# A change to a kernel

A Trainium2 kernel in Tile. Each change is traced through the code before it is run; then its result is given, and at the end why.

## The inputs

From the reference program:

~~~python
D_MODEL = 1024
BATCH = 1
SEQ = 512
DEPTH = 1
HEAD_DIM = 64
ATTN_SCALE = HEAD_DIM ** -0.5
SWA_Q_HEADS = 8
SWA_KV_HEADS = 2
SWA_GROUP = SWA_Q_HEADS // SWA_KV_HEADS
SWA_WINDOW = 128
SWA_BLOCK = 128
MOBA_HEADS = 8
MOBA_BLOCK = 256
MOBA_TOPK = 3
MOBA_Q_CHUNK = 32
NUM_BUCKETS = 32
MAX_EXACT = NUM_BUCKETS // 2
MAX_DISTANCE = 2048
N_ATTN_HEADS = SWA_Q_HEADS + MOBA_HEADS
SWA_Q_W = SWA_Q_HEADS * HEAD_DIM
SWA_KV_W = SWA_KV_HEADS * HEAD_DIM
MOBA_W = MOBA_HEADS * HEAD_DIM
N_BRANCHES = 2
IN_WIDTHS = (SWA_Q_W, SWA_KV_W, SWA_KV_W, MOBA_W, MOBA_W, MOBA_W, D_MODEL, D_MODEL)
IN_TOTAL = SWA_Q_W + 2 * SWA_KV_W + 3 * MOBA_W + N_BRANCHES * D_MODEL
D_FF = 4 * D_MODEL
N_MOD = 6
RMS_EPS = 1e-6
DEPTH_2 = 2
N_EVEN = (DEPTH_2 + 1) // 2
N_ODD = DEPTH_2 // 2
MIX_W = D_MODEL
A_WIDTH = MIX_W // 2
A_GROUPS = 8
A_GDIM = A_WIDTH // A_GROUPS
CHUNK = 128
B_WIDTH = MIX_W // 2
B_HEADS = 8
B_HDIM = B_WIDTH // B_HEADS
QBLOCK = 128
C_HEADS = 4
C_V = MIX_W // C_HEADS
def setup_inputs(seed=0):
    out = dict(first_inputs(seed))
    for name, value in second_inputs(seed + 1).items():
        if name != "x":
            out[name + "_2"] = value
    return out
def setup_inputs(seed=0):
    import zlib
    import numpy as np
    out = dict(_drawn_inputs(seed))
    spreads = {}
    factors = {'norm1_g': 7.591,
     'norm2_g': 2.879,
     'attn_sinks': 64.0,
     'sg_ln_g_2': 4.029,
     'sg_ln_b_2': 8.0,
     'sb_q_norm_g_2': 6.675,
     'sb_k_norm_g_2': 6.704,
     'od_conv_b_2': 8.0,
     'od_i_b_2': 64.0,
     'od_out_norm_g_2': 3.662}
    for name, (base, spread) in spreads.items():
        noise = np.random.default_rng([zlib.crc32(name.encode()), seed]).standard_normal(out[name].shape)
        drawn = base * np.exp(spread * noise) if base else spread * noise
        out[name] = jnp.asarray(drawn.astype(out[name].dtype))
    for name, factor in factors.items():
        out[name] = (out[name] * factor).astype(out[name].dtype)
    return out
~~~

## The kernel

This version passes the check below. Parts that the changes do not touch are left out, as marked.

~~~python
import math
from contextlib import ExitStack
import numpy as np
import concourse.bacc as bacc
import concourse.bass as bass
import concourse.tile as tile
from concourse import mybir
from concourse.bass_utils import run_bass_kernel_spmd
F32 = mybir.dt.float32
F32R = mybir.dt.float32r
I32 = mybir.dt.int32
AF = mybir.ActivationFunctionType
OP = mybir.AluOpType
PSUM = bass.MemoryType.PSUM
DRAM = bass.MemoryType.DRAM
NT = 512
P = 128
HALVES = slice(0, NT // 2), slice(NT // 2, NT)
D = 1024
KT = 8
# ... lines 21 to 28 left out
OFF = 16
# ... lines 30 to 44 left out
class Weave:
    def __init__(self, B):
        self.B, self.t, self.tasks, self.on = B, 0.0, [], False
        self.banks = [0.0] * 3
    def placed(self, ins, out, x):
# ... lines 50 to 53 left out
        for _, c in x.ap[1:]:
# ... lines 55 to 59 left out
    def spawn(self, gen):
        self.tasks.append([gen, 0.0])
    def ready(self):
        for task in self.tasks:
            nb = self.due(task)
            if nb is not None and nb <= self.t:
                return task
        return None
    def due(self, task):
        nb = task[1]() if callable(task[1]) else task[1]
        return None if nb is None else max(nb, self.banks[0])
    def run(self, fill):
        self.on = True
        fill = iter(fill)
        more = True
        while more or self.tasks:
            task = self.ready()
            if task is not None:
# ... lines 78 to 81 left out
            elif more:
# ... lines 83 to 89 left out
        self.on = False
    def skip(self):
        times = [self.due(task) for task in self.tasks]
        self.t = max(self.t, min(v for v in times if v is not None))
class Build:
    def __init__(self, nc, tc, ctx, a, out, dbg=None):
        self.nc, self.tc, self.a, self.out, self.dbg = nc, tc, a, out, dbg
        self.ctx = ctx
        self.weave = Weave(self)
        self.lean = False
        pool = lambda **k: ctx.enter_context(tc.tile_pool(**k))
        self.cn = pool(name="cn", bufs=1)
        self.xp = pool(name="xp", bufs=1)
        self.ap = pool(name="ap", bufs=1)
        self.wp = pool(name="wp", bufs=1)
        self.sm = pool(name="sm", bufs=1)
        self.ps = pool(name="ps", bufs=1, space=PSUM)
        self.dr = pool(name="dr", bufs=1, space=DRAM)
        self.gap(self.sm, 16)
    def gap(self, pool, n):
        self.nc.vector.memset(pool.tile([P, n], F32, name="gap"), 0.0)
    def dump(self, name, ap):
        if self.dbg is not None and name in self.dbg:
            self.nc.sync.dma_start(self.dbg[name], ap)
    def vec(self, name, j=0, n=1):
        o, w = VEC[name]
        return self.vecs[:, o + j:o + j + n]
# ... lines 117 to 140 left out
    def acc(self):
        return self.ps.tile([P, NT], F32, name="acc", bufs=3)
    def pm2(self):
        return self.ps.tile([P, NT], F32, name="pm", bufs=3)
    def pg(self):
        return self.ps.tile([P, NT], F32, name="pg", bufs=1)
    def pmisc(self):
        self.weave.banks = self.weave.banks[1:] + [self.weave.t + BANK]
# ... lines 149 to 166 stand in the diff
        self.weave.placed(self.nc.tensor.matmul(out, w, x, start=start, stop=stop), out, x)
    def tr(self, out, x):
        self.weave.placed(self.nc.tensor.transpose(out, x, self.ident[:x.shape[0], :x.shape[0]]), out, x)
    def mm3(self, acc, wh, wl, xh, xl, start, stop):
        mm = self.mm
        mm(acc, wh, xh, start=start, stop=False)
        mm(acc, wh, xl, start=False, stop=False)
        mm(acc, wl, xh, start=False, stop=stop)
    def gemm_t(self, *args, **kw):
        for _ in self.gemm_t_steps(*args, **kw):
            pass
# ... lines 178 to 189 stand in the diff
            apart = last is not None and ms == [len(srcs) - 1]
            for c in HALVES if apart or (halves and m == 0) else (slice(0, NT),):
                if apart and c.start:
                    accs = [self.acc()]
                if c.start and not apart:
                    lag = (0, 3, 6)
                steps = sorted((i + lag[b], b, i) for i in range(kt) for b in range(len(ms)))
                if late is not None and m == 0:
                    steps = sorted((i >= late, b, i) for i in range(kt) for b in range(len(ms)))
                for _, b, i in steps:
                    k = ks[i]
                    while xs[k] is None:
                        yield "wait"
                    s = slice(k * P, k * P + P)
                    h, l = ws[b]
                    self.mm3(accs[b][:, c], h[:, s], l[:, s], xs[k][0][:, c], xs[k][1][:, c], i == 0, i == kt - 1)
                    yield
                if apart:
                    last(c, accs[0])
            for i, acc in zip(ms, accs):
                if not apart:
                    evac(i, acc)
            m += len(ms)
    def gemm_n_steps(self, srcs, xs, evac):
        accs = [self.acc() for _ in range(3)] + [self.pg()]
        mm = self.mm
        for b in range(4):
            h, l = self.load_w(srcs[b], pool_l=self.lean)
            for i in range(4):
                t = slice(i * P, i * P + P)
                for kk in range(2):
                    k = 2 * b + kk
                    s = slice(kk * NT, kk * NT + NT)
                    xh, xl = xs[k]
                    mm(accs[i], xh[:, t], h[:, s], start=(k == 0), stop=False)
                    mm(accs[i], xl[:, t], h[:, s], start=False, stop=False)
                    mm(accs[i], xh[:, t], l[:, s], start=False, stop=(k == KT - 1))
                    yield
        for i in range(4):
            evac(i, accs[i])
    def act_hl(self, k):
        return (self.ap.tile([P, NT], F32R, name=f"aH{k}"), self.ap.tile([P, NT], F32R, name=f"aL{k}"))
    def split(self, hl, src):
        nc = self.nc
        nc.scalar.activation(hl[0], src, AF.Copy)
        nc.vector.tensor_tensor(hl[1], src, hl[0], op=OP.subtract)
    def rsqrt(self, out, a, eps):
# ... lines 237 to 244 left out
        for _ in range(3):
# ... lines 246 to 248 left out
    def sumsq(self, src, k, tag="ssq", scale=1.0, apart=False):
        nc = self.nc
        if k == 0:
            s = self.sm.tile([P, NT], F32, name=tag, bufs=1)
            nc.scalar.activation(s, src, AF.Square, scale=scale)
            self.cur[tag] = s
        else:
            q = self.sm.tile([P, NT], F32, name="sq", bufs=2)
            nc.scalar.activation(q, src, AF.Square, scale=scale)
            if apart:
                return q
            nc.vector.tensor_tensor(self.cur[tag], self.cur[tag], q, op=OP.add)
    def mean_rows(self, *parts, pool=None):
        ps = (pool or self.pg)()
        for i, q in enumerate(parts):
            self.mm(ps, self.colD.to_broadcast([P, P]), q, start=(i == 0), stop=(i == len(parts) - 1))
        return ps
    def rstd_rows(self, ms, name="R"):
        nc = self.nc
        R = self.sm.tile([P, NT], F32, name=name, bufs=1)
        nc.scalar.activation(R, ms, AF.Ln, bias=self.eps)
        nc.scalar.activation(R, R, AF.Exp, scale=-0.5)
        return R
    def cols_of(self, R, pool=None):
        nc = self.nc
        pc = (pool or self.pg)()
        for i in range(4):
            self.mm(pc[:, i:i + 1], R[0:1, i * P:i * P + P], self.ones[0:1, 0:1], start=True, stop=True)
# ... lines 277 to 279 left out
    def modulate(self, x, k, R, A, shift, hl=None, c=slice(0, NT)):
        nc = self.nc
        h, l = hl or self.act_hl(k)
        t = self.tmp()[:, c]
        nc.vector.scalar_tensor_tensor(t, x[:, c], A[:, k:k + 1], R[:, c], op0=OP.mult, op1=OP.mult)
        b = shift[:, k:k + 1]
        nc.scalar.activation(h[:, c], t, AF.Identity, bias=b)
        nc.vector.scalar_tensor_tensor(l[:, c], t, b, h[:, c].bitcast(F32), op0=OP.add, op1=OP.subtract)
        return h, l
    def split_gain(self, x, k, g):
        nc = self.nc
        h, l = self.act_hl(k)
        nc.scalar.activation(h, x, AF.Copy, scale=g)
        nc.vector.scalar_tensor_tensor(l, x, g, h.bitcast(F32), op0=OP.mult, op1=OP.subtract)
# ... lines 294 to 296 left out
        B = Build(nc, tc, ctx, a, out, dbg)
        B.cur = {}
# ... lines 299 to 301 left out
def block_one(B):
    nc, tc, a = B.nc, B.tc, B.a
    with ExitStack() as st:
        at = st.enter_context(tc.tile_pool(name="at", bufs=1))
        nc.scalar.preload_act_table_set("natural_log_exp_and_others")
        B.tmp = lambda: at.tile([P, NT], F32, name="s2", bufs=16)
        X = []
        for k in range(KT):
            t = B.xp.tile([P, NT], F32, name="X", bufs=8)
# ... lines 311 to 353 left out
                r = B.wp.tile([P, 1024], F32, name="wraw", bufs=4)
# ... lines 355 to 373 left out
        ms = B.pmisc()
        for k in range(KT):
            q = at.tile([P, NT], F32, name="s2", bufs=16)
# ... lines 377 to 382 left out
        R = B.rstd_rows(ms)
# ... lines 384 to 386 left out
        s2 = lambda dt=F32R: at.tile([P, NT], dt, name="s2", bufs=16)
        xt = lambda: B.xp.tile([P, NT], F32R, name="X", bufs=8)
# ... lines 389 to 412 left out
        H = []
        ws = [B.load_w(w_in[m], pool_h=True) for m in range(3)]
# ... lines 415 to 417 left out
        accs = [B.acc() for _ in range(3)] + [B.pg(), B.pout(), B.pmisc()]
# ... lines 419 to 447 left out
        def qk(j):
            hl = []
            def evac(i, acc):
# ... lines 451 to 456 left out
        ms = [None] * 8
# ... lines 458 to 465 left out
        def ev_ya(j, acc):
            ms[j] = B.xp.tile([P, NT], F32, name="X", bufs=8)
# ... lines 468 to 471 left out
        def ev_yb(j, acc):
# ... lines 473 to 475 left out
            hl = (s2(), s2())
            B.split(hl, ms[j])
            MG[j] = hl
        X = []
        def load_x(m):
            t = B.xp.tile([P, NT], F32, name="X", bufs=8)
# ... lines 482 to 484 left out
        def ev_o(m, acc):
# ... lines 486 to 488 left out
            if m == 6:
                end["q"] = B.sm.tile([P, NT], F32, name="sq", bufs=2)
                B.tmp = lambda: at.tile([P, NT], F32, name="gt", bufs=4)
                for c in HALVES:
                    W.spawn(norm2(c))
        end = {"H": [None] * KT, "R": B.sm.tile([P, NT], F32, name="R", bufs=1)}
# ... lines 495 to 509 left out
        def half(c, ks=range(KT)):
            for k in ks:
                end["H"][k] = B.modulate(X[k], k, end["R"], A2, mod[:, 24:32], end["H"][k], c)
        def norm2_end(c, ps):
            R = end["R"][:, c]
# ... lines 515 to 518 left out
        def steps():
# ... lines 520 to 535 left out
            yield from B.gemm_t_steps([a["w_out"][m] for m in range(8)], MG, ev_o, group=3, pool_l=(6, 7),
                                      last=ev_last)
# ... lines 538 to 543 left out
        B.lean = False
# ... lines 545 to 547 left out
        B.X = X
    with ExitStack() as st:
        hp = st.enter_context(tc.tile_pool(name="hp", bufs=1))
        at = hp
        B.tmp = lambda: hp.tile([P, NT], F32, name="hd", bufs=22)
        H = end["H"]
# ... lines 554 to 566 left out
    return bass.AP(tensor=t.tensor, offset=t.offset + P - 1, ap=[t.ap[0], [P, 4], [-1, P]])
# ... lines 568 to 576 left out
    B.strip = B.dr.tile([16, 640], F32, name="strip")
# ... lines 578 to 583 left out
def bias_tile(B, at, h, off, n):
    t = B.strip
    bt = at.tile([P, NT], F32, name="bt", bufs=4)[:, :n]
    src = bass.AP(tensor=t.tensor, offset=t.offset + h * 640 + off, ap=[[1, P], [1, n]])
    B.nc.scalar.dma_start(bt, src)
    return bt
class Attention:
    def __init__(self, B, at):
        self.B, self.at, self.W = B, at, B.weave
        self.free = {"S": 3, "PT": 3}
        self.when, self.pts = {}, {}
        self.start = self.po = 0.0
# ... lines 596 to 604 left out
    def head(self, key, h, b, q, k, strip, spans, qk_banks, pt_banks, times, sink=None):
        B, at, W, free = self.B, self.at, self.W, self.free
# ... lines 607 to 618 left out
        for bank in qk_banks:
# ... lines 620 to 627 left out
            for i in bank:
                n = spans[i][1] - spans[i][0]
                S[i] = big[:, o:o + n]
                nc.vector.tensor_tensor_reduce(out=S[i], in0=scores[i], in1=bias[:, nb - n:], scale=1.0,
                                               scalar=-3e38 if sink is None else sink, op0=OP.add, op1=OP.max,
                                               accum_out=mx[:, i:i + 1])
                o += n
            if bank is not qk_banks[-1]:
                yield W.t
        nc.vector.tensor_scalar(nm, mx, -1.0, None, op0=OP.mult)
        for bank in qk_banks:
            for i in bank:
                nc.scalar.activation(S[i], S[i], AF.Exp, bias=nm[:, i:i + 1], accum_out=sm[:, i:i + 1])
        if sink is not None:
# ... lines 642 to 651 left out
        for bi, bank in enumerate(pt_banks):
            ps, w = B.pmisc(), 0
            for kt in bank:
                qs = [i for i in range(4) if spans[i][0] <= kt * P < spans[i][1]]
                for i in qs:
                    c = kt * P - spans[i][0]
# ... lines 658 to 660 left out
                res[kt] = (pt[:, o + w - n:o + w], qs[0] * P)
            if bi % 2 == 0:
                nc.scalar.activation(pt[:, o:o + w], ps[:, :w], AF.Copy)
# ... lines 664 to 666 left out
            if bank is not pt_banks[-1]:
# ... lines 668 to 670 left out
    def ready(self, kind, j, *needs):
        def f():
# ... lines 673 to 675 left out
            return max([self.po] + [t for _, t in heads] + [self.when[n] for n in needs])
        return f
    def done(self, po, res, j):
        B, at = self.B, self.at
        hl = (at.tile([P, NT], F32R, name="oh", bufs=8), at.tile([P, NT], F32R, name="oh", bufs=8))
        B.split(hl, flip_blocks(po))
        self.free["PT"] += 2
        self.po = self.W.t + 2.0
        yield self.W.t + 1.8
        res[j] = hl
    def swa_pair(self, j, va, res):
        B = self.B
        yield self.ready("a", j, "va")
        po = B.pout()
        for i in range(4):
            for kt in range(max(0, i - 1), i + 1):
                for b in range(2):
                    pt, q0 = self.pts["a", j, b][0][kt]
                    B.mm(po[64 * b:64 * b + 64, i * P:i * P + P], va[:, kt, 64 * b:64 * b + 64],
                         pt[:, i * P - q0:i * P + P - q0], start=(kt == max(0, i - 1)), stop=(kt == i))
        yield from self.done(po, res, j)
    def moba_pair(self, j, vb, res):
        B = self.B
        yield self.ready("b", j, "vb", "wa")
        po = B.pout()
        for kt in range(4):
            for b in range(2):
                h = 2 * j + b
                pt, q0 = self.pts["b", j, b][0][kt]
                B.mm(po[64 * b:64 * b + 64, q0:NT], vb[kt][:, 64 * h:64 * h + 64], pt, start=(kt == 0), stop=(kt == 3))
        yield from self.done(po, res, j)
def mlp(B, hp, w1, w2, H, upd, group=1, pool_l=(), during=None, mid=None, last=None):
    nc = B.nc
    for c in range(4):
        hs = []
        def ev(m, acc):
            r = hp.tile([P, NT], F32, name="rl", bufs=3)
            nc.scalar.activation(r, acc, AF.Relu)
            nc.vector.tensor_tensor(r, r, acc, op=OP.mult)
            hl = (hp.tile([P, NT], F32R, name="hd", bufs=22), hp.tile([P, NT], F32R, name="hd", bufs=22))
            B.split(hl, r)
            hs.append(hl)
        first = dict(group=group, pool_l=pool_l, halves=during is not None) if c == 0 else {}
        for i, _ in enumerate(B.gemm_t_steps([w1[c * 8 + m] for m in range(8)], H, ev, **first)):
            B.weave.on = bool(first) and during is not None and i < 24
            if B.weave.on:
                during(i)
        if mid is not None and c == 0:
            mid()
        B.gemm_t([w2[c * 8 + m] for m in range(8)], hs, lambda m, acc: upd(m, acc, c == 3),
                 last=last if c == 3 else None)
def block_two(B):
    nc, tc, a, X = B.nc, B.tc, B.a, B.X
    with ExitStack() as st:
        ev = st.enter_context(tc.tile_pool(name="ev", bufs=1))
        gg = B.cn.tile([P, 8], F32, name="gg")
# ... lines 732 to 776 stand in the diff
        l = lp.tile([P, w], F32R, name=ln, bufs=bufs)[:, o:o + n]
        self.B.split((h, l), src)
        return h, l
    def weights(self, w, p):
        B, hp, nc = self.B, self.hp, self.B.nc
        r = []
        for b in range(2):
            t = B.wp.tile([P, 1024], F32, name="wraw", bufs=4)
# ... lines 785 to 791 stand in the diff
        add(nc.vector, r[1][:, a], r[1][:, a], r[1][:, b])
        add(nc.vector, eb[:, b], eb[:, a], r[1][:, b])
        v = (hp, "vH", hp, "vL", 3, 1024, 0)
        aw = self.hl(r[1], v)
        add(nc.vector, r[0][:, b], r[0][:, b], eb[:, b])
        eb = self.hl(eb, v)
        c = self.hl(r[0][:, b], (hp, "uH", hp, "uL", 2, 512, 0))
        cut = lambda hl, c: tuple(t[:, c] for t in hl)
        return {1: cut(u, a), 2: cut(u, b), 5: cut(aw, a), 4: cut(aw, b), 7: cut(eb, a), 6: cut(eb, b), 3: c}
    def mm(self, ps, u, q, i):
        s = slice(i * P, i * P + P)
        h, l = u[q]
# ... lines 804 to 869 stand in the diff
            nc.scalar.activation(R2, R2, AF.Exp, scale=-1.0)
        def upd(m, acc, last):
            t = B.sm.tile([P, NT], F32, name="sq", bufs=2)
            nc.vector.tensor_tensor(t, acc, R2, op=OP.mult)
            nc.vector.tensor_tensor(X[m], X[m], t, op=OP.add)
            if last and layer == 0:
                B.sumsq(X[m], m)
                B.dump(f"x4_{m}", X[m])
            if last and layer == 1:
                nc.sync.dma_start(B.out[:, m, :], X[m])
        def end(c, acc):
            t = B.sm.tile([P, NT], F32, name="sq", bufs=2)[:, c]
            nc.vector.tensor_tensor(t, acc[:, c], R2[:, c], op=OP.mult)
            nc.vector.tensor_tensor(X[7][:, c], X[7][:, c], t, op=OP.add)
            nc.sync.dma_start(B.out[:, 7, c], X[7][:, c])
# ... lines 885 to 896 stand in the diff
    nc, a, X = B.nc, B.a, B.X
    w = a["ev_in"]
    s2 = lambda: ev.tile([P, NT], F32, name="s2", bufs=16)
    gqk = B.cn.tile([P, 1], F32, name="gqk")
    nc.vector.tensor_tensor(gqk, B.vec("qg"), B.vec("kg"), op=OP.mult)
    nc.vector.tensor_scalar(gqk, gqk, 0.125, None, op0=OP.mult)
    qs, ks = [None] * 4, [None] * 4
    W = B.weave
    when, row = {}, {}
    def stats():
        l1 = B.sm.tile([P, NT], F32, name="sq", bufs=2)
        m2 = B.sm.tile([P, NT], F32, name="sq", bufs=2)
        R = B.sm.tile([P, NT], F32, name="R", bufs=1)
        er = ev.tile([P, NT], F32, name="er")
        yield W.t + 3.0
        ms = B.mean_rows(B.cur["ssq"], pool=B.pmisc)
        mf = B.mean_rows(B.cur["ssf"], pool=B.pmisc)
        nc.scalar.activation(l1, ms, AF.Ln, bias=B.eps)
        nc.scalar.activation(m2, l1, AF.Exp, scale=-1.0)
# ... lines 916 to 920 left out
        nc.scalar.activation(R, R, AF.Exp, scale=-0.5)
        nc.scalar.activation(l1, l1, AF.Exp, scale=-0.5)
# ... lines 923 to 925 left out
        for k in range(KT):
            nc.vector.scalar_tensor_tensor(X[k], X[k], B.vec("fg", k), l1, op0=OP.mult, op1=OP.mult)
            B.dump(f"xf_{k}", X[k])
    def ev_qk(m, acc):
        t = s2()
        nc.scalar.activation(t, acc, AF.Copy)
        sq = ev.tile([P, NT], F32, name="ge", bufs=3)
        nc.scalar.activation(sq, acc, AF.Square)
        W.spawn(norm_qk(m, t, sq))
    def norm_qk(m, t, sq):
# ... lines 936 to 938 left out
        ps = B.pmisc()
        B.mm(ps, B.cst("hsel"), sq)
# ... lines 941 to 943 left out
        nc.scalar.activation(g, g, AF.Exp, scale=-0.5)
# ... lines 945 to 947 left out
        else:
            nc.vector.tensor_tensor(t, t, g, op=OP.mult)
            ks[j] = t
        when["qk", m] = W.t + 3.5
    vs = []
    def ev_v(i, acc):
        t = s2()
        nc.scalar.activation(t, acc, AF.Copy, scale=row["rc"][:, i:i + 1])
        vs.append(t)
        when["v", i] = W.t + 1.0
    def gelu(t):
        g = ev.tile([P, NT], F32, name="ge", bufs=3)
        c = math.sqrt(2.0 / math.pi)
        nc.scalar.activation(g, t, AF.Square)
# ... lines 962 to 966 left out
        nc.scalar.activation(g, g, AF.Exp, scale=-1.0)
# ... lines 968 to 970 left out
    for t, n in ((lng, "ln_g"), (lnb, "ln_b")):
        s = a[n]
        nc.scalar.dma_start(t, bass.AP(tensor=s.tensor, offset=s.offset, ap=[[0, P], [1, NT]]))
# ... lines 974 to 979 left out
    def ev_vg(i, acc):
        t = s2()
        nc.scalar.activation(t, acc, AF.Copy, scale=row["rc"][:, i:i + 1])
# ... lines 983 to 989 left out
        nc.scalar.activation(rs, rs, AF.Exp, scale=-0.5)
        nc.vector.tensor_scalar(t, t, mv[:, 0:1], rs, op0=OP.subtract, op1=OP.mult)
        nc.gpsimd.tensor_tensor(t, t, lng, op=OP.mult)
        nc.gpsimd.tensor_tensor(t, t, lnb, op=OP.add)
        vg.append(t)
        when["vg"] = W.t + 12.0
    ys, Y = [None] * 8, [None] * 8
    def ev_u(m, acc):
        t = s2()
# ... lines 999 to 1001 left out
    def gate(j, u):
        yield W.t + 7.0
        yield lambda: when.get("vg")
        ps = B.pmisc()
        for n in range(4):
            for b in range(2):
                g = 2 * j + b
                B.mm(ps[64 * b:64 * b + 64, n * P:n * P + P], vg[n][:, 64 * g:64 * g + 64], sgw[:, g, :])
# ... lines 1010 to 1013 left out
        B.dump(f"ya_{j}", u)
        ys[j] = u
        split_y()
    free = {"hl": 2, "z": 3, "start": 0.0}
    def stick_pair(j):
# ... lines 1019 to 1022 left out
        po = B.pout()
        for i in range(4):
            for b in range(2):
                h = 2 * j + b
                A, o = As[b][0], STICK[i]
                B.mm(po[64 * b:64 * b + 64, i * P:NT], vs[i][:, 64 * h:64 * h + 64], A[:, o:o + NT - i * P],
                     start=(i == 0), stop=(i == 3))
        t = ev.tile([P, NT], F32, name="oT", bufs=4)
        nc.scalar.activation(t, po, AF.Copy)
        ys[4 + j] = t
        B.dump(f"yb_{j}", t)
        split_y()
        free["z"] += 2
    def stick_head(j, b, As):
        need = ("qk", 2 * j), ("qk", 2 * j + 1)
        def may():
            if free["hl"] and free["z"] and all(n in when for n in need):
# ... lines 1040 to 1042 left out
        free["hl"] -= 1
        free["z"] -= 1
        r = slice(64 * b, 64 * b + 64)
# ... lines 1046 to 1049 left out
        at = []
        for c in range(3):
            stick_scores(B, ev, qs[j][r], ks[j][r], z, h, l, parts[c])
            at.append(W.t + LAT)
# ... lines 1054 to 1058 left out
        stick_weights(B, z, h, l, parts[2])
        free["hl"] += 1
        As[b] = z, W.t + 2.3
    def split_y():
        for k in range(KT):
            if when.get("H") and ys[k] is not None and Y[k] is None:
                Y[k] = B.act_hl(k)
# ... lines 1066 to 1071 stand in the diff
    def steps():
        yield from B.gemm_t_steps([w[8], w[12], w[9], w[13]], H, ev_qk, group=3)
        for op in ("v", 2, "g", 3):
            if op == "v":
                yield from B.gemm_n_steps([a["ev_v"][b] for b in range(4)], H, ev_v)
            elif op == "g":
                yield from B.gemm_n_steps([a["ev_vg"][b] for b in range(4)], H, ev_vg)
            else:
                j = int(op)
                yield from B.gemm_t_steps([w[8 + j], w[12 + j]], H, lambda m, acc: ev_qk(2 * j + m, acc))
        yield from B.gemm_t_steps([w[m] for m in range(4)], H, ev_u)
        when["H"] = True
        split_y()
        yield from B.gemm_t_steps([a["ev_out"][m] for m in range(8)], Y, ev_o, group=3, ks=(0, 1, 4, 5, 2, 6, 3, 7))
# ... lines 1086 to 1088 left out
    B.lean = True
    W.run(steps())
    B.lean = False
STICK = (0, 512, 1024, 896)
def stick_scores(B, ev, q, k, z, h, l, tiles):
# ... lines 1094 to 1096 left out
    c = slice(o0, o0 + w)
    ps = B.pmisc()
    for i in tiles:
        o = STICK[i] - o0
        B.mm(ps[:, o:o + NT - i * P], k[:, i * P:i * P + P], q[:, i * P:NT])
# ... lines 1102 to 1105 left out
    nc.scalar.activation(z[:, o0 + dg:o0 + w], ps[:, dg:w], AF.Copy)
# ... lines 1107 to 1111 left out
    nc.scalar.activation(h[:, c], e[:, :w], AF.Copy)
    nc.vector.tensor_tensor(l[:, c], e[:, :w], h[:, c], op=OP.subtract)
def stick_weights(B, z, h, l, tiles):
# ... lines 1115 to 1117 left out
    c = slice(o0, o0 + w)
    ps = B.pmisc()
    for i in tiles:
        b, n = STICK[i] - o0, NT - i * P
        for jt in range(i, 4):
            d, oj = (jt - i) * P, STICK[jt]
            wt = B.ntri if jt == i else B.nones
            for s in (h, l):
# ... lines 1126 to 1132 stand in the diff
    def norm():
        yield W.t + 5.0
        nc.scalar.activation(R, B.mean_rows(B.cur["ssq"], pool=B.pmisc), AF.Ln, bias=B.eps)
        nc.scalar.activation(R, R, AF.Exp, scale=-0.5)
        yield W.t + 2.5
        pc = B.pmisc()
        for i in range(4):
            B.mm(pc[:, i:i + 1], R[0:1, i * P:i * P + P], B.ones[0:1, 0:1])
        nc.vector.tensor_copy(rc, pc[:, 0:4])
    w = a["od_in"]
    s2 = lambda: od.tile([P, NT], F32, name="s2", bufs=8)
    rows = od.tile([36, NT], F32, name="grow")
    Fc = od.tile([4, NT], F32, name="Fc")
    rm = od.tile([36, NT], F32, name="rm")
    Mr = od.tile([4, NT], F32, name="Mr")
    cols = od.tile([P, 4, 36], F32, name="gcol")
    mrows = B.dr.tile([4, NT], F32, name="mrows")
    def ev_g(acc):
        nc.vector.tensor_tensor(rows, acc[0:36], R[0:36], op=OP.mult)
        nc.vector.tensor_scalar(rows, rows, B.vec("gateb")[0:36], None, op0=OP.add)
        f = rows[32:36]
        e = od.tile([P, NT], F32, name="th", bufs=2)
# ... lines 1155 to 1157 left out
        nc.vector.scalar_tensor_tensor(Fc, f, 0.0, e[32:36], op0=OP.min, op1=OP.subtract)
        nc.vector.tensor_tensor_scan(Fc, B.ones[0:4, 0:1].to_broadcast([4, NT]), Fc, 0.0, op0=OP.mult, op1=OP.add)
        nc.vector.memset(rm, 0.0)
        nc.vector.tensor_tensor(rm[0:4], rows[0:4], Fc, op=OP.subtract)
        nc.vector.tensor_tensor_scan(Mr, rm[0:4], rm[0:4], 0.0, op0=OP.max, op1=OP.max)
        nc.vector.tensor_tensor(Fc, Fc, Mr, op=OP.add)
        nc.scalar.activation(rm[32:36], Fc, AF.Exp, scale=-1.0)
        yield W.t + 8.0
        ps = B.pmisc()
# ... lines 1167 to 1170 left out
        B.dump("odM", Mr)
    ong = od.tile([P, 8], F32, name="ong5")
    nc.vector.tensor_scalar(ong, B.vec("ong", 0, 8), 0.5, None, op0=OP.mult)
    qc, kc, vv = [None] * 4, [None] * 4, [[None] * 4, [None] * 4]
    def ev_c(m, acc):
        j, isk = m // 2, m % 2
        ch = j + 4 * isk
        p = od.tile([P, NT + 64], F32, name="cp", bufs=2)
        nc.gpsimd.memset(p[:, 0:3], 0.0)
        nc.vector.tensor_tensor(p[:, 3:NT + 3], acc, R, op=OP.mult)
        y = s2()
        nc.scalar.activation(y, p[:, 3:NT + 3], AF.Identity, bias=B.vec("convb", ch), scale=B.vec("convw", 3 * 8 + ch))
        for tap in (2, 1, 0):
            nc.vector.scalar_tensor_tensor(y, p[:, tap:tap + NT], B.vec("convw", tap * 8 + ch), y, op0=OP.mult, op1=OP.add)
        th = od.tile([P, NT], F32, name="th", bufs=2)
        nc.scalar.activation(th, y, AF.Tanh, scale=0.5)
        nc.vector.scalar_tensor_tensor(y, th, 1.0, y, op0=OP.add, op1=OP.mult)
        (kc if isk else qc)[j] = y
    order = []
# ... lines 1190 to 1196 stand in the diff
        yield W.t + 6.0
        pa = B.pmisc()
        for k in range(KT):
            g = slice(32 * (k % 4), 32 * (k % 4) + 32)
            B.mm(pa[g], gw[:, k], B.X[k], start=k < 4, stop=k >= 4)
        part = od.tile([P, NT], F32, name="th", bufs=2)
        nc.scalar.activation(part, pa, AF.Copy)
        yield W.t + 1.5
        pa = B.pmisc()
# ... lines 1206 to 1212 stand in the diff
    def steps():
        yield from B.gemm_t_steps(order, H, ev_c, group=3, pool_l=(0, 1, 3, 4, 5))
        for c in range(2):
            yield from B.gemm_n_steps([a["od_v"][c * 4 + b] for b in range(4)], H, lambda i, acc: ev_v(c, i, acc))
    W.spawn(norm())
    W.spawn(gates())
    W.run(steps())
    cs = 0.25 * 128 ** -0.5
    off = (0, 512, 1024, 896)
# ... lines 1222 to 1232 stand in the diff
            ps = B.pmisc()
            B.mm(ps[:, :n], kc[h][:, i * P:i * P + P], qc[h][:, i * P:], start=True, stop=True)
            nc.vector.scalar_tensor_tensor(wt[:, o:o + n], ps[:, :n], cs, e[:, :n], op0=OP.mult, op1=OP.mult)
        num = od.tile([P, 4, 257], F32, name="num", bufs=2)
        msq = B.sm.tile([P, 4], F32, name="msq", bufs=2)
        for t in range(4):
            ps = B.pmisc()
            for i in range(t + 1):
                o = off[i] + (t - i) * P
                B.mm(ps[:, :257], wt[:, o:o + P], vv[h // 2][i][:, h % 2, :], start=(i == 0), stop=(i == t))
            nc.scalar.activation(num[:, t, :], ps[:, :257], AF.Copy)
            sq = od.tile([P, 256], F32, name="sq", bufs=1)
            nc.scalar.activation(sq, ps[:, :256], AF.Square, accum_out=msq[:, t:t + 1])
# ... lines 1246 to 1251 left out
        nc.vector.scalar_tensor_tensor(q, msq, 1.0 / 256, q, op0=OP.mult, op1=OP.add)
        y = B.sm.tile([P, 4], F32, name="oy", bufs=2)
        B.rsqrt(y, q, 1e-37)
        for t in range(4):
            nc.scalar.activation(num[:, t, :256], num[:, t, :256], AF.Copy, scale=y[:, t:t + 1])
        for f in range(2):
            po = B.pout()
            for t in range(4):
                B.tr(po[:, t * P:t * P + P], num[:, t, f * P:f * P + P])
            Y = od.tile([P, NT], F32, name="yt", bufs=8)
            nc.scalar.activation(Y, po, AF.Copy, scale=ong[:, 2 * h + f:2 * h + f + 1])
            ys.append(Y)
    res = []
    def ev_og(m, acc):
        g = od.tile([P, NT], F32, name="th", bufs=2)
        nc.vector.tensor_tensor(g, acc, R, op=OP.mult)
        tanh = nc.scalar.activation(g, g, AF.Tanh, scale=0.5)
        if m == 7:
# ... lines 1270 to 1276 stand in the diff
    return res
def blk_t(w):
    k, n = w.shape
    kt = min(k // P, KT)
    c = k // (kt * P)
    return np.ascontiguousarray(
        w.reshape(c, kt, P, n // P, P).transpose(0, 3, 2, 1, 4).reshape(c * (n // P), P, kt * P))
# ... lines 1284 to 1316 left out
def layout(ins):
# ... lines 1318 to 1323 left out
    two = lambda v: np.concatenate([v, v]).reshape(P, 1)
    d["vecs"] = np.ascontiguousarray(np.concatenate([
        cols(f["c"], 8), cols(f["ada_b"], 48), cols(f["norm1_g"], 8), cols(f["norm2_g"], 8), cols(f["final_g"], 8),
        cols(f["mix_norm_g_2"], 16), cols(f["mlp_norm_g_2"], 16), two(f["sb_q_norm_g_2"][0]), two(f["sb_k_norm_g_2"][0]),
        cols(f["od_conv_w_2"][0], 32), cols(f["od_conv_b_2"], 8), cols(f["od_out_norm_g_2"], 8),
        np.broadcast_to(f["attn_sinks"], (P, 8)), gateb], axis=1))
    d["x"] = np.ascontiguousarray(f["x"][0].T.reshape(KT, P, NT).transpose(1, 0, 2))
    w = f["ada_w"][0]
    d["ada"] = np.ascontiguousarray(w[:, :2048].reshape(KT, P, 2, 8, P).transpose(3, 1, 0, 2, 4).reshape(8, P, 2048))
# ... lines 1333 to 1340 left out
    d["w1"] = blk_t(f["w_mlp_in"][0])
# ... lines 1342 to 1359 left out
    d["od_gate"] = np.ascontiguousarray(g.reshape(KT, P, 32).transpose(1, 0, 2).reshape(P, 256))
    d["od_out"] = blk_t(f["od_w_out_2"][0])
    return d
def kernel(**inputs):
# ... lines 1364 to 1366 left out
    out = nc.dram_tensor("out", (P, KT, NT), F32, kind="ExternalOutput").ap()
# ... lines 1368 to 1373 left out
~~~

## The check

Each version is built for the chip and then run in the instruction-level simulator with its race detector on. The run must end, and the outputs must be finite and agree with the reference within bounds. A version can fail by a data race, a semaphore race, a deadlock, NaN or inf, wrong values, a read of memory that it has not written, or a refusal by the build. The simulator fills memory that was never written with NaN and refuses most reads of bytes that still belong to an earlier tile. Tile gives a tile its slot at its first write; tiles of one tag take their slots in the order in which the code first writes them, while other ready work may be reordered; a deadlock over slots is found when the kernel is built.

## Change 1, to the kernel above

~~~diff
--- before.py
+++ after.py
@@ -149,18 +149,18 @@
         return self.ps.tile([P, NT], F32, name="pm", bufs=3)
     def pout(self):
         return self.ps.tile([P, NT], F32, name="po", bufs=1)
-    def load_w(self, src, n=1024, pools=None, pool_h=False, pool_l=False):
+    def load_w(self, src, n=1024, pools=None, pool_h=False, pool_l=False, off=0):
         nc = self.nc
         (hp, hn, hb), (lp, ln, lb) = pools or ((self.wp, "wH", 3), (self.wp, "wL", 3))
         r = self.wp.tile([P, 1024], F32, name="wraw", bufs=4)
         nc.sync.dma_start(r[:, :n], src)
         w = 1024 if pools else 1024 + 64
-        h = hp.tile([P, w], F32R, name=hn, bufs=hb)
+        h = hp.tile([P, w], F32R, name=hn, bufs=hb)[:, off:]
         if pool_h:
             nc.gpsimd.tensor_scalar(h[:, :n], r[:, :n], 1.0, 0.0, op0=OP.mult, op1=OP.add)
         else:
             nc.scalar.activation(h[:, :n], r[:, :n], AF.Copy)
-        l = lp.tile([P, w], F32R, name=ln, bufs=lb)
+        l = lp.tile([P, w], F32R, name=ln, bufs=lb)[:, off:]
         (nc.gpsimd if pool_l else nc.vector).tensor_tensor(l[:, :n], r[:, :n], h[:, :n], op=OP.subtract)
         return h, l
     def mm(self, out, w, x, start=True, stop=True):
@@ -178,12 +178,12 @@
     def gemm_n(self, *args):
         for _ in self.gemm_n_steps(*args):
             pass
-    def gemm_t_steps(self, srcs, xs, evac, group=1, kt=KT, pool_l=(), ks=None, halves=False, last=None, late=None):
+    def gemm_t_steps(self, srcs, xs, evac, group=1, kt=KT, pool_l=(), ks=None, halves=False, last=None, late=None, shift=()):
         m = 0
         while m < len(srcs):
             g = group if m == 0 else 1
             ms = list(range(m, min(m + g, len(srcs))))
-            ws = [self.load_w(srcs[i], kt * P, pool_l=i in pool_l or self.lean) for i in ms]
+            ws = [self.load_w(srcs[i], kt * P, pool_l=i in pool_l or self.lean, off=OFF if i in shift else 0) for i in ms]
             accs = [self.acc() for _ in ms]
             lag = (0, 0, 3)
             ks = ks or range(kt)
@@ -732,45 +732,56 @@
         nc.vector.tensor_tensor(gg, B.vec("fg", 0, 8), B.vec("mixg", 0, 8), op=OP.mult)
         H = [B.split_gain(X[k], k, gg[:, k:k + 1]) for k in range(KT)]
         even_mixer(B, ev, H)
-    sq_mlp(B, 0)
+    with ExitStack() as st:
+        sq_mlp(B, 0, st.enter_context(tc.tile_pool(name="yp0", bufs=1)))
+    st1 = ExitStack()
+    yp = st1.enter_context(tc.tile_pool(name="yp1", bufs=1))
     with ExitStack() as st:
         od = st.enter_context(tc.tile_pool(name="od", bufs=1))
         H = [B.split_gain(X[k], k, B.vec("mixg", 8 + k)) for k in range(KT)]
-        Y = odd_mixer(B, od, H)
-        def od_o(m, acc):
-            nc.vector.tensor_tensor(X[m], X[m], acc, op=OP.add)
-            B.sumsq(X[m], m)
-            B.dump(f"x5_{m}", X[m])
-        B.gemm_t([a["od_out"][m] for m in range(8)], Y, od_o, group=3)
-    sq_mlp(B, 1)
+        Y = odd_mixer(B, od, yp, H)
+    def od_o(m, acc):
+        nc.vector.tensor_tensor(X[m], X[m], acc, op=OP.add)
+        B.sumsq(X[m], m)
+        B.dump(f"x5_{m}", X[m])
+    B.gemm_t([a["od_out"][m] for m in range(8)], Y, od_o, group=3)
+    with st1:
+        sq_mlp(B, 1, yp)
 class Pairs:
-    def __init__(self, B, hp, X, gain):
-        self.B, self.hp = B, hp
+    def __init__(self, B, hp, yp, X, w, gain):
+        self.B, self.hp, self.yp = B, hp, yp
         nc = B.nc
+        self.u0 = [B.load_w(w[b], off=OFF) for b in range(2)]
+        g = [hp.tile([P, 4, NT], F32R, name=n) for n in ("gH", "gL")]
+        B.gap(hp, 16)
+        self.t, self.x1, self.x2 = [], [], []
+        for i in range(4):
+            t = hp.tile([P, 1024], F32, name="rl", bufs=4)
+            for b, hl in enumerate(((g[0][:, i], g[1][:, i]), B.act_hl(2 * i))):
+                u = t[:, b * NT:b * NT + NT]
+                nc.scalar.activation(u, X[2 * i + b], AF.Copy, scale=gain(2 * i + b))
+                B.split(hl, u)
+                (self.x1, self.x2)[b].append(hl)
+            self.t.append(t)
+    def sums(self):
+        B, hp, nc = self.B, self.hp, self.B.nc
         lo, hi = HALVES
         self.x = []
-        g = [hp.tile([P, 4, NT // 2], F32R, name=n) for n in ("gH", "gL")]
-        tmp = lambda: hp.tile([P, 1024], F32, name="rl", bufs=4)
+        cut = lambda hl, c: tuple(t[:, c] for t in hl)
         for i in range(4):
-            t1, t2, e, f = [t[:, c] for t in (tmp(), tmp()) for c in (slice(0, NT), slice(NT, 2 * NT))]
-            for t, k in ((t1, 2 * i), (t2, 2 * i + 1)):
-                nc.scalar.activation(t, X[k], AF.Copy, scale=gain(k))
-            x11 = g[0][:, i], g[1][:, i]
-            B.split(x11, t1[:, lo])
-            nc.vector.tensor_tensor(e[:, lo], t1[:, lo], t1[:, hi], op=OP.subtract)
-            swap = lambda t: bass.AP(tensor=t.tensor, offset=t.offset + NT // 2, ap=[t.ap[0], [-(NT // 2), 2], [1, NT // 2]])
-            nc.vector.tensor_tensor(f.rearrange("p (a b) -> p a b", a=2), swap(t2), swap(t1), op=OP.subtract)
-            b = B.act_hl(2 * i)
-            B.split(b, t2)
-            nc.vector.scalar_tensor_tensor(e[:, hi], e[:, lo], -1.0, t2[:, hi], op0=OP.mult, op1=OP.subtract)
-            nc.vector.tensor_tensor(f[:, hi], f[:, lo], f[:, hi], op=OP.subtract)
+            t1, t2 = self.t[i][:, :NT], self.t[i][:, NT:]
+            sub = lambda out, x, y: nc.vector.tensor_tensor(out, x, y, op=OP.subtract)
+            sub(t2[:, lo], t2[:, lo], t1[:, lo])
+            sub(t1[:, lo], t1[:, lo], t1[:, hi])
+            sub(t1[:, hi], t2[:, hi], t1[:, hi])
+            nc.vector.scalar_tensor_tensor(t2[:, hi], t1[:, lo], -1.0, t2[:, hi], op0=OP.mult, op1=OP.subtract)
+            sub(t2[:, lo], t1[:, hi], t2[:, lo])
             eh = B.act_hl(2 * i + 1)
-            B.split(eh, e)
+            B.split(eh, t1)
             fh = tuple(hp.tile([P, NT], F32R, name=f"f{n}{i}") for n in "HL")
-            B.split(fh, f)
-            cut = lambda hl, c: tuple(t[:, c] for t in hl)
-            self.x.append({1: x11, 2: cut(b, lo), 3: cut(b, hi), 5: cut(eh, lo), 6: cut(eh, hi),
-                           7: cut(fh, lo), 4: cut(fh, hi)})
+            B.split(fh, t2)
+            self.x.append({1: cut(self.x1[i], lo), 2: cut(self.x2[i], lo), 3: cut(self.x2[i], hi),
+                           5: cut(eh, lo), 7: cut(eh, hi), 4: cut(fh, lo), 6: cut(fh, hi)})
     def hl(self, src, ring):
         (hp, hn, lp, ln, bufs, w, o), n = ring, src.shape[1]
         h = hp.tile([P, w], F32R, name=hn, bufs=bufs)[:, o:o + n]
@@ -785,7 +796,7 @@
             nc.sync.dma_start(t, w[2 * p + b])
             r.append(t)
         a, b = slice(0, 512), slice(512, 1024)
-        eb = hp.tile([P, 1024], F32, name="eb", bufs=2)
+        eb = hp.tile([P, 1024], F32, name="eb", bufs=1)
         add = lambda eng, out, x, y: eng.tensor_tensor(out, x, y, op=OP.add)
         add(nc.vector, eb[:, a], r[0][:, a], r[1][:, a])
         u = self.hl(r[0], (B.wp, "wH", B.wp, "wL", 3, 1024 + 64, OFF))
@@ -804,66 +815,57 @@
         xh, xl = self.x[i][q]
         self.B.mm3(ps, h[:, s], l[:, s], xh, xl, i == 0, i == 3)
     def done(self, r, hs, p):
-        nc = self.B.nc
-        for c, sign in ((slice(0, NT), 1.0), (slice(NT, 2 * NT), -1.0)):
-            nc.scalar.activation(r[:, c], r[:, c], AF.Relu, scale=sign)
-        nc.scalar.activation(r, r, AF.Square)
-        h, l = (self.hp.tile([P, 1024], F32R, name="hd", bufs=8) for _ in range(2))
+        self.B.nc.scalar.activation(r, r, AF.Square)
+        h, l = (self.yp.tile([P, 1024], F32R, name="hd", bufs=8) for _ in range(2))
         self.B.split((h, l), r)
         for n in range(2):
             c = slice(n * NT, n * NT + NT)
             hs[2 * p + n] = h[:, c], l[:, c]
-    def pair(self, w, p, hs, opening=False):
+    def opening(self, w, hs):
+        B, nc = self.B, self.B.nc
+        accs = [B.acc() for _ in range(2)]
+        for i in range(4):
+            for b, x in enumerate((self.x1[i], self.x2[i])):
+                s = slice((4 * b + i) * P, (4 * b + i) * P + P)
+                for acc, (h, l) in zip(accs, self.u0):
+                    B.mm3(acc, h[:, s], l[:, s], x[0], x[1], i == b == 0, i == 3 and b == 1)
+        r = self.hp.tile([P, 1024], F32, name="rl", bufs=4)
+        for n in range(2):
+            nc.scalar.activation(r[:, n * NT:n * NT + NT], accs[n], AF.Relu)
+        self.done(r, hs, 0)
+    def pair(self, w, p, hs):
         B, nc = self.B, self.B.nc
         half = NT // 2
         lo, hi = slice(0, half), slice(half, NT)
         u = self.weights(w, p)
-        pm, z = B.pm2, (B.pg, B.pout)[p % 2]
-        if opening:
-            pairs = {}
-            ps = {q: bank()[:, lo] for q, bank in ((1, pm), (2, pm), (6, pm), (7, z), (5, B.acc), (3, B.acc), (4, B.acc))}
+        x, y, z, v = B.pm2(), B.pm2(), (B.pg, B.pout)[p % 2](), B.acc()
+        ps = {1: x[:, lo], 7: x[:, hi], 2: y[:, lo], 6: y[:, hi], 5: z[:, lo], 3: v[:, lo], 4: v[:, hi]}
+        for q in (1, 2, 6, 7, 5, 3, 4):
             for i in range(4):
-                for q in (1, 2, 6, 7, 5, 3, 4):
-                    self.mm(ps[q], u, q, i)
-        else:
-            x, y, z, v = pm(), pm(), z(), B.acc()
-            pairs = {2: y, 3: v}
-            ps = {1: x[:, lo], 7: x[:, hi], 2: y[:, lo], 6: y[:, hi], 5: z[:, lo], 3: v[:, lo], 4: v[:, hi]}
-            for q in (1, 2, 6, 7, 5, 3, 4):
-                for i in range(4):
-                    self.mm(ps[q], u, q, i)
+                self.mm(ps[q], u, q, i)
         r = self.hp.tile([P, 1024], F32, name="rl", bufs=4)
         at = lambda a, n=1: r[:, a * half:(a + n) * half]
         two = lambda t: t.rearrange("p (a b) -> p a b", b=half)
         twice = lambda t: t[:, None, :].to_broadcast([P, 2, half])
-        def add(out, x, q, q2=None):
-            if q2 is None:
-                nc.vector.tensor_tensor(out, x, ps[q], op=OP.add)
-            elif q in pairs:
-                nc.vector.tensor_tensor(out, x, pairs[q], op=OP.add)
-            else:
-                for n, k in enumerate((q, q2)):
-                    nc.vector.tensor_tensor(out[:, n * half:n * half + half], x[:, n * half:n * half + half], ps[k], op=OP.add)
+        add = lambda out, a, b: nc.vector.tensor_tensor(out, a, b, op=OP.add)
         nc.scalar.activation(at(3), ps[1], AF.Copy)
-        if opening:
-            add(at(0), at(3), 2)
-            add(at(1), at(3), 6)
-        else:
-            nc.vector.tensor_tensor(two(at(0, 2)), twice(at(3)), two(y), op=OP.add)
-        add(at(2), at(1), 7)
+        add(two(at(0, 2)), twice(at(3)), two(y))
+        add(at(2), at(1), ps[7])
         out = bass.AP(tensor=r.tensor, offset=r.offset + half, ap=[r.ap[0], [2 * half, 2], [1, half]])
-        nc.vector.tensor_tensor(out, two(at(1, 2)), twice(ps[5]), op=OP.add)
-        add(at(1, 2), at(1, 2), 3, 4)
+        add(out, two(at(1, 2)), twice(ps[5]))
+        add(at(1, 2), at(1, 2), v)
+        for n, sign in enumerate((1.0, -1.0)):
+            c = slice(n * NT, n * NT + NT)
+            nc.scalar.activation(r[:, c], r[:, c], AF.Relu, scale=sign)
         self.done(r, hs, p)
-def sq_mlp(B, layer):
+def sq_mlp(B, layer, yp):
     nc, tc, a, X = B.nc, B.tc, B.a, B.X
     w1, w2 = a[f"mlp1_{layer}"], a[f"mlp2_{layer}"]
     with ExitStack() as st:
         hp = st.enter_context(tc.tile_pool(name=f"hq{layer}", bufs=1))
         B.weave.on = True
         B.lean = False
-        M = Pairs(B, hp, X, lambda k: B.vec("mlpg", 8 * layer + k))
-        B.gap(hp, 16)
+        M = Pairs(B, hp, yp, X, w1, lambda k: B.vec("mlpg", 8 * layer + k))
         R2 = B.sm.tile([P, NT], F32, name="R", bufs=1)
         def norm():
             nc.scalar.activation(R2, B.mean_rows(B.cur["ssq"]), AF.Ln, bias=B.eps)
@@ -885,12 +887,14 @@
         for c in range(4):
             hs = [None] * 8
             w = w1[c * 8:c * 8 + 8]
-            for p in range(4):
-                M.pair(w, p, hs, c == 0 and p == 0)
             if c == 0:
+                M.opening(w, hs)
                 norm()
+                M.sums()
+            for p in range(c == 0, 4):
+                M.pair(w, p, hs)
             for _ in B.gemm_t_steps([w2[c * 8 + m] for m in range(8)], hs, lambda m, acc: upd(m, acc, c == 3),
-                                    group=3, late=6, last=end if layer and c == 3 else None):
+                                    group=3, late=6, last=end if layer and c == 3 else None, shift=(7,) if c < 3 else ()):
                 pass
         B.weave.on = False
 def even_mixer(B, ev, H):
@@ -1066,6 +1070,7 @@
                 nc.scalar.activation(Y[k][0], ys[k], AF.Copy)
                 (nc.gpsimd if k in (0, 1, 4, 5) else nc.vector).tensor_tensor(Y[k][1], ys[k], Y[k][0], op=OP.subtract)
     def ev_o(m, acc):
+        B.lean = False
         nc.vector.tensor_tensor(X[m], X[m], acc, op=OP.add)
         B.sumsq(X[m], m)
         B.dump(f"x3_{m}", X[m])
@@ -1126,7 +1131,7 @@
                 B.mm(ps[:, b + d:b + n], wt, s[:, oj:oj + n - d], start=(jt == i and s is h), stop=(jt == 3 and s is l))
     nc.vector.tensor_tensor(z[:, c], z[:, c], ps[:, :w], op=OP.add)
     nc.scalar.activation(z[:, c], z[:, c], AF.Exp)
-def odd_mixer(B, od, H):
+def odd_mixer(B, od, yp, H):
     nc, a, W = B.nc, B.a, B.weave
     R = B.sm.tile([P, NT], F32, name="R", bufs=1)
     rc = B.sm.tile([P, 4], F32, name="rc", bufs=2)
@@ -1190,7 +1195,6 @@
     for j in range(4):
         order += [w[j], w[4 + j]]
     gw = od.tile([P, KT, 32], F32, name="gw")
-    B.gap(od, 40)
     nc.scalar.dma_start(gw.rearrange("p a b -> p (a b)"), a["od_gate"])
     nc.vector.tensor_tensor(gw, gw, B.vec("mixg", 8, 8)[:, :, None].to_broadcast([P, KT, 32]), op=OP.mult)
     def gates():
@@ -1206,7 +1210,7 @@
         B.mm(pa[0:36], B.cst("gsel"), part)
         yield from ev_g(pa)
     def ev_v(c, i, acc):
-        t = od.tile([P, 576], F32, name="v", bufs=8)[:, :514].rearrange("p (a b) -> p a b", a=2)
+        t = od.tile([P, 514], F32, name="v", bufs=8)[:, :].rearrange("p (a b) -> p a b", a=2)
         nc.gpsimd.memset(t[:, :, 256:257], 1.0)
         nc.scalar.activation(t[:, :, 0:256], acc.rearrange("p (a b) -> p a b", a=2), AF.Copy, scale=rc[:, i:i + 1])
         vv[c][i] = t
@@ -1222,11 +1226,11 @@
     ys = []
     for h in range(4):
         wt = od.tile([P, 1280], F32, name="W", bufs=2)
-        mb = od.tile([P, NT], F32, name="mb", bufs=2)
+        mb = yp.tile([P, 1024], F32, name="hd", bufs=8)[:, :NT]
         nc.scalar.dma_start(mb, bass.AP(tensor=mrows.tensor, offset=mrows.offset + h * NT, ap=[[0, P], [1, NT]]))
         for i in range(4):
             n, o = NT - i * P, off[i]
-            e = od.tile([P, NT], F32, name="tw", bufs=3)
+            e = yp.tile([P, 1024], F32, name="hd", bufs=8)
             nc.vector.tensor_scalar(e[:, :n], mb[:, i * P:], cols[:, i, h:h + 1], 0.0, op0=OP.subtract, op1=OP.max)
             nc.scalar.activation(e[:, :n], e[:, :n], AF.Exp, scale=-1.0)
             nc.gpsimd.tensor_tensor(e[:, :P], e[:, :P], B.cst("causal"), op=OP.mult)
@@ -1270,7 +1274,8 @@
             B.exp_table(tanh)
         nc.vector.scalar_tensor_tensor(ys[m], g, 1.0, ys[m], op0=OP.add, op1=OP.mult)
         B.dump(f"oy_{m}", ys[m])
-        hl = (od.tile([P, NT], F32R, name="s2", bufs=8), od.tile([P, 576], F32R, name="v", bufs=8)[:, :NT])
+        t = yp.tile([P, 1024], F32R, name="hd", bufs=8)
+        hl = t[:, :NT], t[:, NT:]
         B.split(hl, ys[m])
         res.append(hl)
     B.gemm_t([w[8 + m] for m in range(8)], H, ev_og)
~~~

### Trace

1. Hunks in order.
- `load_w`: new `off`; `wH`/`wL` views `[:, off:]` of 1088 columns.
- `gemm_t_steps`: `shift` selects `off=OFF` (16).
- `block_two`: pools `yp0`, `yp1`; `od_out` gemm moves after `od` closes.
- `Pairs.__init__`/`sums`: two early weight loads, `gH`/`gL` doubled to `[P,4,512]`, four `rl` tiles held, sums in place, new map `x`.
- `eb`: bufs 2 to 1.
- `done`/`opening`/`pair`/`sq_mlp`: `hd` moves to `yp`; plain opening on two `acc` banks; Relu moves into `pair`.
- MLP loop: `opening`, `norm`, `sums`, then pairs; `shift=(7,)`.
- `ev_o`: `B.lean = False`.
- `odd_mixer`: gains `yp`; gap removed; `v` 576 to 514; `mb`, `e` and `ev_og` results take `hd`.

2. Offset bounds. `[:, 16:]` leaves 1072 columns and `[:, :n]` takes 1024; the last weight slice ends at column 1040 of 1088. The start is 64 bytes in, aligned for a 4-byte element.

3. Do the sums match the old operands? Let t1 = [a b], t2 = [c d]. Old map: 5 = a−b, 7 = d−b, 6 = b−a−d, 4 = (d−b)−(c−a). New order: t2lo = c−a; t1lo = a−b; t1hi = d−b; t2hi = −(a−b)−d; t2lo = (d−b)−(c−a). Each line reads b and d before they are overwritten. `eh` = t1 gives 5 (lo), 7 (hi); `fh` = t2 gives 4 (lo), 6 (hi). Entries 1, 2, 3 are a, c, d, split in `__init__` before the in-place writes. All seven agree.

4. Does `opening` need the −1 sign on its second output? With r0 = [P Q], r1 = [S T], `weights` gives 1: P, 2: Q, 5: S+T, 4: T, 7: P+S, 6: P+S+T, 3: P+Q+S+T. Then at0 = Pa+Qc, at1 = m1+m6+m5+m3 = Pb+Qd, at3 = m1+m6+m7+m5 = −(Sb+Td), at2 = m1+m6+m7+m4 = −(Sa+Tc). The sign arises in the algebra, not in the stored weights. `opening` forms P·X[2i]+Q·X[2i+1] directly: i=0,b=0 takes columns 0:128 with X0; i=0,b=1 takes 512:640 with X1; i=3,b=1 takes 896:1024 with X7. An unsigned `AF.Relu` is right for both. Start is set at `i == b == 0`, stop at i=3,b=1, one bank per group.

5. Does `rl` (bufs=4) deadlock? `__init__` fills all four slots with `self.t[0..3]`, last read in `sums`. `opening` asks for a fifth tile, written in code before `sums`. Its Relu needs one of the `self.t` tiles released, so a trip of `sums`, likely trip 0, must make its last reads first. That trip needs `aH1`/`aL1` and `fH0`/`fL0`. The earlier holders of `aH1` are `Y[1]` of the even mixer (layer 0) or `H[1]` of the odd mixer (layer 1), whose gemms precede the final `X`. `sums` writes no new `rl`, `acc` or `hd` tile. It is ready work that may move ahead of the waiting Relu, so no cycle forms. Pair 1's `r` is sixth and takes the slot of another `t` tile or of the opening's `r`.

6. Weight and PSUM rings. `u0` holds two of three `wH`/`wL` slots until the opening matmuls, which besides `u0` need only `gH`/`gL`, `aH0/2/4/6`, `aL0/2/4/6` and two `acc` banks. Pair 1 takes the third `wH` and third `acc`; pair 2's `v` gets a bank once the Relu of step 5 has run. With one `eb` slot, the next `add` into it follows `self.hl(eb, v)`, whose `vH` slot frees after the previous pair's matmuls; those need nothing from the later pair.

7. `hd` in `yp1` (bufs=8). Each head takes `mb` plus four `e`; `mb` lives to i=3, five tiles at most. Head 0 uses tiles 1 to 5, head 1 tiles 6 to 10, where 9 and 10 reuse tiles whose reads lie in head 0. `e[:, :n]`, `e[:, :P]` and `mb[:, i*P:]` read only written columns. `ev_og` then holds exactly eight tiles until the `od_out` gemm ends. The first `done` of layer 1 depends on `X`, which that gemm finishes. `od_o` touches `X` and `sm` only, so closing `od` earlier strands no read. `od` and then, after it has closed, `hq1` nest in `yp1`. In the MLP each chunk takes eight `hd` tiles, released by its `w2` gemm.

8. Small hunks. `v` at 514 columns rearranges to `[2,257]`, with column 256 set and 0:256 copied. `B.lean = False` moves later `wL` subtractions from GpSimd to VectorE, SBUF operands only. `norm()` still writes `R2` before any `upd`; `range(True, 4)` is 1..3. Each `add` in `pair` has one PSUM input.

9. SBUF, bytes per partition. Standing pools as printed: `X` 16384, `ap` 32768, `wp` 16384+26112, `sm` 10240 (`ssq`, `ssf`, `sq`, `R`): 101888, without `cn` and small tiles.
Old `hq`: g 8192, rl 16384, f 16384, v 24576, u 8192, eb 8192, hd 32768, gap 64 = 114752; total 216640. That exceeds the roughly 208 KiB (212992) that the Trainium skill, "SBUF — State Buffer", gives with the 16 KiB scratch reserved, yet that version builds. So this build's limit lies between 216640 and the active 229376.
New MLP phase: +8192 −4096 = 118848; total 220736.
New odd phase: s2 16384, four rows 8192, gcol 576, th 4096, ong 32, cp 4608, gw 1024, v 16448, W 10240, num 8224, sq 1024, yt 16384 = 87232; plus `yp1` 32768 = 120000; total 221888, or about 222100 with padding. That leaves about 7.2 KB under 229376 for `cn`, small tiles and any scratch. The sizes of `cn` and the build options are in lines left out, so the sum cannot be closed.

10. Weighing. Values agree in steps 3 and 4, and no read lacks a writer. The riskiest new access is the fifth `rl` write in `opening`; it is closed by `B.split(fh, t2)` in `sums`, which releases `t[0]` without depending on that write. The open fault is space: the peak rises about 5.3 KB above a total known to build, and a refusal would be met first if the margin is smaller than that. The printed lines stay under 224 KiB and show no overflow. A pass is expected, with refusal for space the main alternative and a slot deadlock a distant one.

Verdict before the run: it passes the check (chance of passing: 62 in 100).

### Result

The version passed the check.

## Why change 1 passed

A near version deadlocked:

~~~text
DeadlockException: Deadlock detected!
Tile vH_8030 (needed by I-8032, InstActivation from kernel.py::234) is waiting for a slot of tag 'vH' (without tag= or offset=, a tile's tag is its name) of pool 'hq0' (bufs=3); all of that tag's slots are held by vH_7899, vH_7904, vH_8025.
Tile eb_8143 (needed by I-8144, InstTensorTensor from kernel.py::802) is waiting for a slot of tag 'eb' (without tag= or offset=, a tile's tag is its name) of pool 'hq0' (bufs=1); all of that tag's slots are held by eb_8017.
[cut]
~~~

From that version to this one (the hunks that bear on the fault; 6 others are left out):

~~~diff
--- before.py
+++ after.py
@@ -770,19 +771,16 @@
         for i in range(4):
             t1, t2 = self.t[i][:, :NT], self.t[i][:, NT:]
-            ef = self.hidden()
-            e, f = ef[:, :NT], ef[:, NT:]
-            nc.vector.tensor_tensor(e[:, lo], t1[:, lo], t1[:, hi], op=OP.subtract)
-            swap = lambda t: bass.AP(tensor=t.tensor, offset=t.offset + NT // 2, ap=[t.ap[0], [-(NT // 2), 2], [1, NT // 2]])
-            nc.vector.tensor_tensor(f.rearrange("p (a b) -> p a b", a=2), swap(t2), swap(t1), op=OP.subtract)
-            nc.vector.scalar_tensor_tensor(e[:, hi], e[:, lo], -1.0, t2[:, hi], op0=OP.mult, op1=OP.subtract)
-            nc.vector.tensor_tensor(f[:, hi], f[:, lo], f[:, hi], op=OP.subtract)
+            sub = lambda out, x, y: nc.vector.tensor_tensor(out, x, y, op=OP.subtract)
+            sub(t2[:, lo], t2[:, lo], t1[:, lo])
+            sub(t1[:, lo], t1[:, lo], t1[:, hi])
+            sub(t1[:, hi], t2[:, hi], t1[:, hi])
+            nc.vector.scalar_tensor_tensor(t2[:, hi], t1[:, lo], -1.0, t2[:, hi], op0=OP.mult, op1=OP.subtract)
+            sub(t2[:, lo], t1[:, hi], t2[:, lo])
             eh = B.act_hl(2 * i + 1)
-            B.split(eh, e)
+            B.split(eh, t1)
             fh = tuple(hp.tile([P, NT], F32R, name=f"f{n}{i}") for n in "HL")
-            B.split(fh, f)
+            B.split(fh, t2)
             self.x.append({1: cut(self.x1[i], lo), 2: cut(self.x2[i], lo), 3: cut(self.x2[i], hi),
-                           5: cut(eh, lo), 6: cut(eh, hi), 7: cut(fh, lo), 4: cut(fh, hi)})
-    def hidden(self, dt=F32):
-        return self.yp.tile([P, 1024], dt, name="hd", bufs=8)
+                           5: cut(eh, lo), 7: cut(eh, hi), 4: cut(fh, lo), 6: cut(fh, hi)})
     def hl(self, src, ring):
         (hp, hn, lp, ln, bufs, w, o), n = ring, src.shape[1]
@@ -819,5 +817,5 @@
     def done(self, r, hs, p):
         self.B.nc.scalar.activation(r, r, AF.Square)
-        h, l = self.hidden(F32R), self.hidden(F32R)
+        h, l = (self.yp.tile([P, 1024], F32R, name="hd", bufs=8) for _ in range(2))
         self.B.split((h, l), r)
         for n in range(2):
~~~

The exposed place is chunk 0 of `sq_mlp`, where `Pairs.__init__` fills all four `rl` slots with `self.t` and `opening` asks for a fifth. That write gets a slot only when `sums` has made its last read of a `self.t` tile. Here `sums` works in place, from `sub(t2[:, lo], t2[:, lo], t1[:, lo])` to `B.split(fh, t2)`, and takes only `act_hl(2 * i + 1)` and the `fH`/`fL` tiles, none of which `opening` writes first. It can therefore run ahead.

The near version had `ef = self.hidden()` in `sums`, a tile of tag `hd`. `done`, called by `opening`, writes two `hd` tiles earlier in the code, and by the check's rule tiles of one tag are first written in code order. So `ef` waits for those two, they wait for `r`, `r` waits for an `rl` slot, and the slot waits for reads that write `ef`. Free `hd` slots do not help.

The printed message names only `vH_8030` and `eb_8143` in pool `hq0`. These are likely downstream: the `vH` holders are read by matmuls that need `eh` and `fh` from `sums`, and `eb_8017` is released by the split that wants a `vH` slot. The rest is cut.

On a chip. No chip run of this version is shown, and a pass in the simulator leaves that open.

The trace in hindsight. Step 5 decided it: `sums` "writes no new `rl`, `acc` or `hd` tile", which is the difference from the near version. The totals 101888, 114752, 118848, 87232 and 221888 recount. Step 9 rested on left-out lines (`cn`, small tiles, the build's limit) and left the sum open; the result settles that the pools fit in this build. Step 5's claim that all earlier holders of `aH1` finish before the final `X` leaned partly on left-out lines. The build also settles the `eb` bufs=1 point of step 6, since a deadlock over slots is found there: the near message names `eb`, but this version has the same single slot and builds.

To carry over. When a change writes a tile of a full ring before the code that releases that ring, check that the releasing code takes no tile of a tag whose earlier tile, in code order, depends on the waiting write.
